# A change to a kernel

A Trainium2 kernel in raw Bass. Each change is traced through the code before it is run; then its result is given, and at the end why.

## The inputs

From the reference program:

~~~python
D_MODEL = 1024
BATCH = 1
SEQ = 512
DEPTH = 2
N_MIXERS = 2
N_GDN_LAYERS = (DEPTH + 1) // 2
N_DIFF_LAYERS = DEPTH // 2
GDN_HEADS = 8
GDN_DK = 128
GDN_DV = 128
GDN_QK = GDN_HEADS * GDN_DK
GDN_V = GDN_HEADS * GDN_DV
GDN_CONV = 4
GDN_CHUNK = 64
GDN_IN = 2 * GDN_QK + 2 * GDN_V + 2 * GDN_HEADS
DIFF_HEADS = 8
DIFF_HD = D_MODEL // (2 * DIFF_HEADS)
DIFF_IN = 3 * D_MODEL
DIFF_Q_BLOCK = 128
ROPE_THETA = 10000.0
FFN_HIDDEN = 2816
FFN_CONV = 3
DEEPNORM_ALPHA = (2.0 * DEPTH) ** 0.25
DEEPNORM_BETA = (8.0 * DEPTH) ** -0.25
LN_EPS = 1e-5
RMS_EPS = 1e-6
kernel_name = "hybrid_gdn_diffattn_convffn_deepnorm"
_drawn_inputs = setup_inputs
def setup_inputs(seed: int = 0) -> dict:
    key = jax.random.key(seed)
    ks = jax.random.split(key, 24)
    f32 = jnp.float32
    nrm = lambda k, shape, s: jax.random.normal(k, shape, f32) * s
    x = jax.random.normal(ks[0], (BATCH, SEQ, D_MODEL), f32)
    offset = jax.random.randint(ks[1], (BATCH, 1), 0, 4096, dtype=jnp.int32)
    positions = offset + jnp.arange(SEQ, dtype=jnp.int32)[None, :]
    ng, nd = N_GDN_LAYERS, N_DIFF_LAYERS
    conv_ch = 2 * GDN_QK + GDN_V
    dt = jnp.exp(jax.random.uniform(ks[2], (ng, GDN_HEADS), f32, math.log(1e-3), math.log(1e-1)))
    return {
        "x": x,
        "positions": positions,
        "gdn_w_in": nrm(ks[3], (ng, D_MODEL, GDN_IN), D_MODEL ** -0.5),
        "gdn_conv_w": nrm(ks[4], (ng, GDN_CONV, conv_ch), GDN_CONV ** -0.5),
        "gdn_a_log": jnp.log(jax.random.uniform(ks[5], (ng, GDN_HEADS), f32, 1.0, 16.0)),
        "gdn_dt_bias": dt + jnp.log(-jnp.expm1(-dt)),
        "gdn_norm_w": 1.0 + nrm(ks[6], (ng, GDN_DV), 0.02),
        "gdn_w_out": nrm(ks[7], (ng, GDN_V, D_MODEL), GDN_V ** -0.5 * DEEPNORM_BETA),
        "diff_w_in": nrm(ks[8], (nd, D_MODEL, DIFF_IN), D_MODEL ** -0.5),
        "diff_lam_q1": nrm(ks[9], (nd, DIFF_HD), 0.1),
        "diff_lam_k1": nrm(ks[10], (nd, DIFF_HD), 0.1),
        "diff_lam_q2": nrm(ks[11], (nd, DIFF_HD), 0.1),
        "diff_lam_k2": nrm(ks[12], (nd, DIFF_HD), 0.1),
        "diff_subln_w": 1.0 + nrm(ks[13], (nd, 2 * DIFF_HD), 0.02),
        "diff_w_out": nrm(ks[14], (nd, D_MODEL, D_MODEL), D_MODEL ** -0.5 * DEEPNORM_BETA),
        "ffn_w_up": nrm(ks[15], (DEPTH, D_MODEL, 2 * FFN_HIDDEN), D_MODEL ** -0.5),
        "ffn_conv_w": nrm(ks[16], (DEPTH, FFN_CONV, 2 * FFN_HIDDEN), FFN_CONV ** -0.5),
        "ffn_conv_b": nrm(ks[17], (DEPTH, 2 * FFN_HIDDEN), 0.01),
        "ffn_w_down": nrm(ks[18], (DEPTH, FFN_HIDDEN, D_MODEL), FFN_HIDDEN ** -0.5 * DEEPNORM_BETA),
        "ln_mix_g": 1.0 + nrm(ks[19], (DEPTH, D_MODEL), 0.02),
        "ln_mix_b": nrm(ks[20], (DEPTH, D_MODEL), 0.01),
        "ln_ffn_g": 1.0 + nrm(ks[21], (DEPTH, D_MODEL), 0.02),
        "ln_ffn_b": nrm(ks[22], (DEPTH, D_MODEL), 0.01),
    }
def setup_inputs(seed=0):
    import zlib
    import numpy as np
    out = dict(_drawn_inputs(seed))
    spreads = {}
    factors = {'gdn_norm_w': 24.165,
     'diff_lam_q1': 34.724,
     'diff_lam_k1': 50.096,
     'diff_lam_k2': 33.04,
     'diff_subln_w': 24.876,
     'ffn_conv_b': 8.0,
     'ln_mix_b': 3.1,
     'ln_ffn_b': 3.054,
     'diff_lam_q2': 8.0}
    for name, (base, spread) in spreads.items():
        noise = np.random.default_rng([zlib.crc32(name.encode()), seed]).standard_normal(out[name].shape)
        drawn = base * np.exp(spread * noise) if base else spread * noise
        out[name] = __import__('jax').numpy.asarray(drawn.astype(out[name].dtype))
    for name, factor in factors.items():
        out[name] = (out[name] * factor).astype(out[name].dtype)
    return out
~~~

## The kernel

This version passes the check below. Parts that the changes do not touch are left out, as marked.

~~~python
from contextlib import ExitStack
import math
import numpy as np
import concourse.bass as bass
from concourse import mybir
F32 = mybir.dt.float32
F32R = mybir.dt.float32r
I32 = mybir.dt.int32
ALU = mybir.AluOpType
ACT = mybir.ActivationFunctionType
AX = mybir.AxisListType
ds = bass.ds
P = 128
T = 512
NT = T // P
D = 1024
KT = D // P
HEADS = 8
PAIRS = HEADS // 2
HD = 64
FFN = 2816
JT = FFN // P
DEPTH = 2
ALPHA = (2.0 * DEPTH) ** 0.25
# ... lines 25 to 31 left out
RAW = 4
LEVELS = [2, 4, 8, 16, 32, 64]
GDN_AHEAD = HEADS - 1
ATT_AHEAD = HEADS - 2
DOWN_PARTS = [(0, 8), (8, 8), (16, 6)]
C_GDN_IN = 0
C_GDN_OUT = C_GDN_IN + 4 * HEADS
# ... lines 39 to 55 left out
BOTH = (0, 1)
def numbered(keys):
    return {k: i + 1 for i, k in enumerate(keys)}, len(keys)
# ... lines 59 to 78 left out
def build(nc, a):
    ctx = ExitStack()
    with ctx:
# ... lines 82 to 85 left out
        xT = sb("xT", [P, KT, T])
# ... lines 87 to 99 left out
        ident = sb("ident", [P, P])
        upto = sb("upto", [P, P])
        after = sb("after", [P, P])
# ... lines 103 to 110 left out
        gdec = sb("gdec", [P, NT, HEADS])
# ... lines 112 to 114 left out
        heads_row = sb("heads_row", [P, 2, HEADS])
        small = sb("small", [P, 16])
        eps = sb("eps", [P, 3])
        lamv = sb("lamv", [P, 4, HD])
# ... lines 119 to 126 left out
        x_in = place("uh0", 0, "x_in", [P, NT, D])
        rows = place("uh", 0, "rows", [P, 5, P])
        w_ab = place("uh", 2, "w_ab", [P, KT, 2 * HEADS])
        pos_i = place("uh", 3, "pos_i", [P, T], I32)
# ... lines 131 to 133 left out
        inv_f = place("uh", 7, "inv_f", [P, 1])
# ... lines 135 to 138 left out
        qT, kT, vT, gT = ([place("y", 4 * e + i, f"{n}T{e}", [P, T]) for e in BOTH] for i, n in enumerate("qkvg"))
# ... lines 140 to 144 left out
        GL, GU, MB, ER, DT, DD, LT, TM, TT, RW, RV, QD = (pair(n, i) for i, n in enumerate(
            ["GL", "GU", "MB", "ER", "DT", "DD", "LT", "TM", "TT", "RW", "RV", "QD"]))
        PB, WN, KD, AT, LM = GL, GU, MB, DT, DD
        S_V = pair("SV", 12, (P, 2, P))
        v_tok = place("y", 0, "v_tok", [P, NT, D])
# ... lines 150 to 163 left out
        bank = [ctx.enter_context(nc.psum_tensor(f"bank{i}", [P, T], F32)) for i in range(8)]
# ... lines 165 to 167 left out
        hi_ready, lo_ready, chunk_done = sem("hi_ready"), sem("lo_ready"), sem("chunk_done")
        bank_read = [sem("bank_read0"), sem("bank_read1")]
        x_loaded, params_loaded, stored = sem("x_loaded"), sem("params_loaded"), sem("stored")
        masks_ready, eps_ready = sem("masks_ready"), sem("eps_ready")
        turned, turned_out = sem("turned"), sem("turned_out")
        x_split = sem("x_split")
        x_hi_ready = sem("x_hi_ready")
        vec_turned, vec_ready = sem("vec_turned"), sem("vec_ready")
        ab_psum, ab_dve, ab_act = sem("ab_psum"), sem("ab_dve"), sem("ab_act")
# ... lines 177 to 187 left out
        def wait_read(eng, r, half_t):
            eng.wait_ge(bank_read[r % 2], half_t + 2)
# ... lines 190 to 206 left out
        w_gdn = a["gdn_w_in"][0]
# ... lines 208 to 210 left out
        def split_hi(act, base, it, r):
            act.wait_ge(raw_loaded[r % RAW], 16 * (base // RAW + it + r // RAW + 1))
            if not (isinstance(it, int) and base + RAW * it + r < 2):
                act.wait_ge(chunk_done, base + RAW * it + r - 1)
            nc.scalar.activation(w_hi[:, r % 2, :], raw[:, r % RAW, :], ACT.Copy).then_inc(hi_ready, 1)
        def split_lo(dve, base, it, r):
            dve.wait_ge(hi_ready, base + RAW * it + r + 1)
            nc.vector.tensor_tensor(w_lo[:, r % 2, :], raw[:, r % RAW, :], w_hi[:, r % 2, :].bitcast(F32),
                                    ALU.subtract).then_inc(lo_ready, 1)
        def products(out, r, k0, n, total, rhs_hi, rhs_lo):
# ... lines 221 to 227 left out
            last.then_inc(chunk_done, 1)
        block = ctx.enter_context(nc.Block())
        @block.sync
        def _(sp):
            def load(base, it, r, src, first=False):
                if not first:
                    sp.wait_ge(lo_ready, base + RAW * it + r - 3)
                nk, nn = src.shape[1], src.shape[2]
                dst = raw[:, r % RAW, 0:nk * nn].rearrange("p (k n) -> p k n", k=nk)
                sp.dma_start(dst, src).then_inc(raw_loaded[r % RAW], 16)
            def load_gdn(it, r, first=False):
                tile = ORDER[r % RAW] * HEADS + r // RAW
                load(C_GDN_IN, 2 * it, r, tile_of(w_gdn, (2 * it + tile) * P), first)
# ... lines 241 to 254 left out
            for i in range(NT):
                sp.dma_start(x_in[:, i, :], a["x"][0, i * P:(i + 1) * P, :]).then_inc(x_loaded, 16)
# ... lines 257 to 264 left out
            with sp.Fori(0, 2) as it:
                for r in range(4):
                    load(C_V, it, r, w_att[r * 2 * P:(r + 1) * 2 * P, ds(2 * D + it * T, T)]
                         .rearrange("(k p) n -> p k n", p=P))
            with sp.Fori(0, PAIRS) as it:
                for r in range(4):
                    load(C_QK, it, r, tile_of(w_att, (r % 2) * D + (2 * it + r // 2) * P))
            load_out(C_ATT_OUT, a["diff_w_out"][0])
            load_up(1)
            load_down(1)
            out_t = yT[:, :, :].rearrange("p k t -> p (k t)").rearrange("p (i d) -> p i d", i=NT)
            for i in range(NT):
                sp.wait_ge(turned_out, 2 * (i + 1))
                sp.dma_start(a["out"][0, i * P:(i + 1) * P, :], out_t[:, i, :]).then_inc(stored, 16)
# ... lines 279 to 308 stand in the diff
                ins.then_inc(masks_ready, 1)
                pool.wait_ge(masks_ready, m[0])
            def select(view, op, fill, base, pattern, cm):
                made(nc.gpsimd.affine_select(out=view, in_=view, compare_op=op, fill=fill, base=base,
                                             pattern=pattern, channel_multiplier=cm))
            made(nc.gpsimd.memset(ident[:, :], 0.0))
            select(ident[:, :], ALU.not_equal, 1.0, 0, [[-1, P]], 1)
            made(nc.gpsimd.memset(ones[:, :], 1.0))
            made(nc.gpsimd.memset(upto[:, :], 1.0))
            select(upto[:, :], ALU.is_ge, 0.0, 0, [[1, P]], -1)
            made(nc.gpsimd.memset(after[:, :], 1.0))
            select(after[:, :], ALU.is_gt, 0.0, 0, [[-1, P]], 1)
            made(nc.gpsimd.memset(mean_d[:, :], 1.0 / D))
            made(nc.gpsimd.memset(mean_h[:, :], 1.0 / P))
            made(nc.gpsimd.memset(level[:, :, :], 0.0))
            for i, s in enumerate([1] + LEVELS):
# ... lines 325 to 337 left out
            assert m[0] == N_MASKS
# ... lines 339 to 342 left out
            pool.wait_ge(ab_dve, AB_DVE)
            pool.wait_ge(x_split, KT)
            pool.wait_ge(vec_ready, 5)
# ... lines 346 to 348 left out
            with pool.Fori(0, PAIRS) as it:
                for e in BOTH:
# ... lines 351 to 354 left out
                    nc.gpsimd.tensor_tensor(GU[e][:, :, :], rep(upto[:, :]), bc(gdec, h), ALU.mult).then_inc(d_pool, 1)
                    nc.gpsimd.tensor_tensor(GL[e][:, :, :], rep(after[:, :]), bc(gdec, h), ALU.mult).then_inc(d_pool, 1)
                    nc.gpsimd.tensor_tensor(MB[e][:, :, :], rep(after[:, :]), bc(beta, h), ALU.mult).then_inc(d_pool, 1)
# ... lines 358 to 362 left out
                    nc.gpsimd.tensor_tensor(DT[e][:, :, :], DT[e][:, :, :], rep(upto[:, :]),
# ... lines 364 to 371 left out
                    nc.gpsimd.tensor_tensor(TT[e][:, :, :], TT[e][:, :, :], rep(ident[:, :]),
# ... lines 373 to 396 left out
            def ln_start(i):
                if i in (0, 2):
                    pool.wait_ge(chunk_done, C_GDN_OUT if i == 0 else C_ATT_OUT)
                else:
                    pool.wait_ge(chunk_done, C_DOWN[i // 2])
# ... lines 402 to 410 left out
                                        ALU.mult).then_inc(rope_pool, 1)
            def take_v(g):
                nc.gpsimd.tensor_copy(vh[:, :, :], v_tok[:, :, ds(g * P, P)]).then_inc(v_head, 1)
            rope_cos(0, 0)
            rope_cos(0, 1)
            take_v(0)
            with pool.Fori(0, HEADS - 1) as h:
                for kind in range(2):
                    rope_cos(h + 1, kind)
                pool.wait_ge(t_pe, 1 + TP_N * h + TP["pv"])
                take_v(h + 1)
            ln_start(2)
# ... lines 423 to 436 stand in the diff
            act.wait_ge(ab_dve, 3)
            nc.scalar.activation(z, z, ACT.Exp, scale=-1.0).then_inc(ab_act, 1)
            nc.scalar.activation(ab[:, 1, :, HEADS:], b_in, ACT.Exp, scale=-1.0).then_inc(ab_act, 1)
            act.wait_ge(ab_act, 1)
            nc.scalar.activation(z, z, ACT.Ln, bias=ones[:, 0:1]).then_inc(ab_act, 1)
            nc.scalar.activation(heads_row[:, 0, :], heads_row[:, 0, :], ACT.Exp).then_inc(ab_act, 1)
            act.wait_ge(ab_psum, 6)
            nc.scalar.activation(bege[:, :, :], bank[2][:, 64:96].rearrange("p (n h) -> p n h", n=NT),
                                 ACT.Exp).then_inc(ab_act, 1)
            nc.scalar.activation(kdecs[:, :, :], bank[2][:, 96:128].rearrange("p (n h) -> p n h", n=NT),
                                 ACT.Exp).then_inc(ab_act, 1)
            act.wait_ge(lam_dve, 2)
            nc.scalar.activation(small[:, 2:4], small[:, 0:2], ACT.Exp).then_inc(lam_act, 1)
            for i, t in enumerate((sin, cos)):
                act.wait_ge(rope_dve, 2 + 8 * (i + 1))
                nc.scalar.activation(t[:, :], t[:, :], ACT.Sin).then_inc(rope_act, 1)
            def tap(h, r):
                act.wait_ge(chunk_done, 4 * h + r + 1)
                act.wait_ge(in_act, 1 + IA_N * h + (IA["q silu"] if r == 3 else 0))
                nc.scalar.activation(scr[:, r % 2, :], bank[r % 2][:, :], ACT.Copy,
                                     scale=gcw(3, (r - 1) * 8 + h)).then_inc(in_act, 1)
            def silu(h, e, r):
                dst = (qT, kT, vT)[r - 1][e]
                wait_read(act, r, 2 * h + r // 2)
                nc.scalar.activation(dst[:, :], scr[:, r % 2, :], ACT.Silu).then_inc(in_act, 1)
                if r < 3:
                    act.wait_ge(in_act, 1 + IA_N * h + IA["qk"[r - 1] + " silu"])
                    nc.scalar.activation(sq_qk[r - 1][:, :], dst[:, :], ACT.Square).then_inc(in_act, 1)
            def norm_ln(h, e, i):
                act.wait_ge(in_sums, 2 * h + i + 1)
                nc.scalar.activation(sq_qk[i][:, :], X(e, i)[:, :], ACT.Ln, bias=bias_rms).then_inc(in_act, 1)
# ... lines 468 to 476 stand in the diff
                def pe(name):
                    act.wait_ge(d_pe, 1 + h * PE_N + PE_AT[name])
                for src, i, dst in (("er", 2, ER), ("d", 0, DD), ("dT", 1, DT)):
                    pe(src)
                    nc.scalar.activation(dst[e][:, :, :], v3(X(e, i)), ACT.Exp).then_inc(d_act, 1)
                silu(h, e, 3)
                pe("lt")
                nc.scalar.activation(LT[e][:, :, :], v3(X(e, 0)), ACT.Copy).then_inc(d_act, 1)
                if more:
                    split_hi(act, C_GDN_IN, h, 6)
                    gate(h + 1, 1 - e)
                    split_hi(act, C_GDN_IN, h, 7)
                    tap(h + 1, 1)
                    silu(h + 1, 1 - e, 1)
                    split_hi(act, C_GDN_IN, h, 8)
                    tap(h + 1, 2)
                pe("v0")
                nc.scalar.activation(S_V[e][:, 1, :], X(e, 1)[:, 0:P], ACT.Copy).then_inc(d_act, 1)
                pe("w")
                nc.scalar.activation(WN[e][:, :, :], v3(X(e, 0)), ACT.Copy, scale=-1.0).then_inc(d_act, 1)
                if more:
                    silu(h + 1, 1 - e, 2)
                for n in range(1, NT):
                    pe(f"v{n}")
                    nc.scalar.activation(S_V[e][:, 1, :], X(e, 1)[:, n * P:(n + 1) * P], ACT.Copy).then_inc(d_act, 1)
                    if more and n < 3:
                        norm_ln(h + 1, 1 - e, n - 1)
                pe("o")
                nc.scalar.activation(PB[e][:, :, :].rearrange("p n t -> p (n t)"), X(e, 2)[:, :],
                                     ACT.Square).then_inc(d_act, 1)
                if more:
                    split_hi(act, C_GDN_IN, h, 9)
                    tap(h + 1, 3)
                rms = LT[e][:, :, :].rearrange("p n t -> p (n t)")
                pe("ms")
                nc.scalar.activation(rms, X(e, 0)[:, :], ACT.Ln, bias=bias_rms).then_inc(d_act, 1)
                if more:
                    norm_exp(h + 1, 0)
# ... lines 515 to 522 stand in the diff
            split_hi(act, C_GDN_IN, 0, 4)
            tap(0, 2)
            silu(0, 0, 2)
            norm_ln(0, 0, 0)
            norm_ln(0, 0, 1)
            split_hi(act, C_GDN_IN, 0, 5)
            tap(0, 3)
            norm_exp(0, 0)
            norm_exp(0, 1)
            with act.Fori(0, PAIRS - 1) as it:
                for e in BOTH:
                    step(2 * it + e, e, True)
            step(HEADS - 2, 0, True)
            step(HEADS - 1, 1, False)
            def out_tiles(i, base, parts):
                n = len(parts)
                last = base + KT * n == CHUNKS
                def body(it):
                    for r in range(4 * n):
                        if not (last and isinstance(it, int) and it == 1 and r + 2 >= 4 * n):
                            split_hi(act, base, n * it, r + 2)
# ... lines 544 to 556 left out
            def norm(i):
# ... lines 558 to 561 left out
                nc.scalar.activation(scr[:, 0, :], bank[6][:, :], ACT.Copy).then_inc(ln_act, 1)
                for m in range(KT):
                    act.wait_ge(ln_dve, LN_N * i + LN["x", m])
                    nc.scalar.activation(xT[:, m, :], yT[:, m, :], ACT.Identity, bias=ln_b(i, m),
                                         scale=ln_g(i, m)).then_inc(x_hi_ready, 1)
                    if i < 2 * DEPTH - 1:
                        act.wait_ge(x_hi_ready, 2 * KT * (i + 1) + 2 * m + 1)
                        nc.scalar.activation(x_hi[:, m, :], xT[:, m, :], ACT.Copy).then_inc(x_hi_ready, 1)
            def ffn(l):
                with act.Fori(0, JT // 2) as it:
                    for r in range(4):
                        s, gate = r // 2, r % 2 == 0
                        p = JT * l + 2 * it + s
                        split_hi(act, C_UP[l], it, r + 2)
                        acc = (acc_a if gate else acc_b)[:, s, :]
                        t = 2 * it + s + (0 if gate else JT)
                        act.wait_ge(chunk_done, C_UP[l] + 4 * it + r + 1)
                        nc.scalar.activation(acc, bank[r % 2][:, :], ACT.Identity, bias=fcb(l, t),
                                             scale=fcw(l, 2, t)).then_inc(f_act, 1)
                        if gate:
                            wait_read(act, 0, T_UP[l] // 2 + 2 * it + s)
                            nc.scalar.activation(acc, acc, ACT.Silu).then_inc(f_act, 1)
                        else:
                            act.wait_ge(f_dve, 1 + 4 * p + 3)
                            nc.scalar.activation(u_hi[:, ds(2 * it + s, 1), :].rearrange("p a t -> p (a t)"), acc,
                                                 ACT.Copy).then_inc(f_act, 1)
# ... lines 588 to 592 left out
            with act.Fori(0, 2) as it:
                for r in range(4):
                    split_hi(act, C_V, it, r + 2)
                act.wait_ge(chunk_done, C_V + 4 * it + 4)
                for tb in range(NT):
                    nc.scalar.activation(v_tok[:, tb, ds(it * T, T)], bank[2 + tb][:, :], ACT.Copy).then_inc(v_out, 1)
            def take(g, kind):
                act.wait_ge(chunk_done, C_QK + 2 * g + kind + 1)
                if not (isinstance(g, int) and g == 0):
                    act.wait_ge(rope_pool, 2 * g + kind - 1)
                nc.scalar.activation(qk_raw[kind][:, :], bank[kind][:, :], ACT.Copy,
                                     scale=(HD ** -0.5 if kind == 0 else 1.0)).then_inc(bank_read[kind], 1)
            def step(it, r):
# ... lines 606 to 614 left out
                def turned_p(qb):
                    W = (qb + 1) * P
                    act.wait_ge(t_pe, 1 + h * TP_N + TP["turn", qb])
                    nc.scalar.activation(PTs[qb % 2][:, 0:W], bank[2][:, 0:W], ACT.Copy).then_inc(t_act, 1)
                exps(0)
                exps(1)
                split_hi(act, C_QK, it, 2 * r + 3)
# ... lines 622 to 625 left out
                if more:
                    take(h + 1, 0)
                    split_hi(act, C_QK, it, 2 * r + 4)
# ... lines 629 to 638 left out
            split_hi(act, C_QK, 0, 2)
# ... lines 640 to 645 left out
            out_tiles(2, C_ATT_OUT, [0])
            norm(2)
            ffn(1)
            out_tiles(3, C_DOWN[1], DOWN_PARTS)
            norm(3)
        @block.vector
        def _(dve):
            nc.vector.memset(eps[:, 0:1], RMS_EPS)
            nc.vector.memset(eps[:, 2:3], RMS_EPS * SMALL * SMALL)
            nc.vector.memset(small[:, :], 0.0)
            for i, s in enumerate([*bank_read, in_act, in_dve, d_pe, d_dve, d_act, d_pool, f_act, f_dve, v_out,
                                   t_pe, t_dve, t_act, rope_head]):
# ... lines 658 to 669 stand in the diff
                nc.vector.tensor_copy(vec[:, i, 0:nr], bank[3 + i][:, 0:nr]).then_inc(vec_ready, 1)
            dve.wait_ge(params_loaded, 16 * N_PARAMS)
            dve.wait_ge(ab_psum, 4)
            nc.vector.tensor_copy(ab[:, 0, :, :], bank[2][:, 0:64].rearrange("p (n h) -> p n h", n=NT)).then_inc(ab_dve, 1)
            dve.wait_ge(ab_dve, 1)
            a_in, z = ab[:, 0, :, 0:HEADS], ab[:, 1, :, 0:HEADS]
            row = heads_row[:, 1, :].unsqueeze(1).to_broadcast([P, NT, HEADS])
            nc.vector.tensor_tensor(a_in, a_in, row, ALU.add).then_inc(ab_dve, 1)
            dve.wait_ge(ab_dve, 2)
            nc.vector.scalar_tensor_tensor(z, a_in, -1.0, a_in, ALU.mult, ALU.max).then_inc(ab_dve, 1)
            nc.vector.tensor_scalar(a_in, a_in, 0.0, None, ALU.max).then_inc(ab_dve, 1)
            dve.wait_ge(ab_act, 2)
            nc.vector.tensor_scalar(ab[:, 1, :, HEADS:], ab[:, 1, :, HEADS:], 1.0, None, ALU.add).then_inc(ab_dve, 1)
            dve.wait_ge(ab_dve, 5)
            nc.vector.reciprocal(beta[:, :, :], ab[:, 1, :, HEADS:]).then_inc(ab_dve, 1)
            dve.wait_ge(ab_act, 4)
            nc.vector.tensor_tensor(a_in, a_in, z, ALU.add).then_inc(ab_dve, 1)
            dve.wait_ge(ab_dve, 7)
            nc.vector.scalar_tensor_tensor(gdec[:, :, :], a_in, -1.0,
                                           heads_row[:, 0, :].unsqueeze(1).to_broadcast([P, NT, HEADS]),
                                           ALU.mult, ALU.mult).then_inc(ab_dve, 1)
            dve.wait_ge(ab_act, 6)
            nc.vector.tensor_tensor(bege[:, :, :], bege[:, :, :], beta[:, :, :], ALU.mult).then_inc(ab_dve, 1)
            for i in range(2):
                ins = nc.vector.tensor_tensor(lamp[:, i, :], lamv[:, 2 * i, :], lamv[:, 2 * i + 1, :], ALU.mult)
            ins.then_inc(lam_dve, 1)
# ... lines 696 to 701 left out
            dve.wait_ge(vec_ready, 5)
            nc.vector.tensor_scalar(att_w, att_nw, 1.0 - LAM_INIT, None, ALU.mult).then_inc(lam_dve, 1)
            nc.vector.tensor_copy(ang[:, :], pos_i[:, :]).then_inc(rope_dve, 1)
            dve.wait_ge(rope_dve, 1)
            nc.vector.tensor_scalar(ang[:, :], ang[:, :], inv_f[:, 0:1], None, ALU.mult).then_inc(rope_dve, 1)
            k = 2
            for t, shift in ((sin, 0.0), (cos, 0.25)):
# ... lines 709 to 712 left out
                src = ang
                for i, part in enumerate(two_pi_parts()):
                    dve.wait_ge(rope_dve, k + 2 + i)
                    nc.vector.scalar_tensor_tensor(t[:, :], turns[:, :], -part, src[:, :], ALU.mult,
                                                   ALU.add).then_inc(rope_dve, 1)
                    src = t
# ... lines 719 to 723 left out
            def tap(h, r, j):
# ... lines 725 to 730 left out
                ins = nc.vector.scalar_tensor_tensor(acc[:, sh:T], bank[r % 2][:, 0:T - sh], gcw(3 - sh, i * 8 + h),
                                                     acc[:, sh:T], ALU.mult, ALU.add)
                ins.then_inc(in_dve if j < 2 else bank_read[r % 2], 1)
            def norms(h, e):
                for i, name in enumerate("qk"):
# ... lines 736 to 739 left out
            def step(h, e, more):
# ... lines 741 to 768 left out
                nc.vector.tensor_tensor(TM[e][:, :, :], TM[e][:, :, :], rep(ident[:, :]), ALU.add).then_inc(d_dve, 1)
# ... lines 770 to 777 left out
                if more:
                    split_lo(dve, C_GDN_IN, h, 6)
                masked(0)
                added(0)
                if more:
                    split_lo(dve, C_GDN_IN, h, 7)
# ... lines 784 to 797 left out
                if more:
                    split_lo(dve, C_GDN_IN, h, 8)
# ... lines 800 to 813 left out
                if more:
                    split_lo(dve, C_GDN_IN, h, 9)
                    for j in range(3):
                        tap(h + 1, 3, j)
                    norms(h + 1, 1 - e)
                out, slot = TM[e][:, :, :].rearrange("p n t -> p (n t)"), ds(h, 1)
                u = u_hi[:, slot, :].rearrange("p a t -> p (a t)")
                dve.wait_ge(d_act, 1 + h * ACT_N + ACT_AT["rms"])
                nc.vector.tensor_tensor(TM[e][:, :, :], v3(X(e, 2)), LT[e][:, :, :], ALU.mult).then_inc(d_dve, 1)
                own("o1")
                nc.vector.scalar_tensor_tensor(out, out, gdn_nw, gT[e][:, :], ALU.mult, ALU.mult).then_inc(d_dve, 1)
                own("og")
                nc.vector.tensor_copy(u, out).then_inc(d_dve, 1)
# ... lines 827 to 833 stand in the diff
            split_lo(dve, C_GDN_IN, 0, 4)
            for j in range(3):
                tap(0, 2, j)
            split_lo(dve, C_GDN_IN, 0, 5)
            for j in range(3):
                tap(0, 3, j)
            norms(0, 0)
            with dve.Fori(0, PAIRS - 1) as it:
                for e in BOTH:
                    step(2 * it + e, e, True)
            step(HEADS - 2, 0, True)
            step(HEADS - 1, 1, False)
            def out_tiles(i, base, parts):
                n = len(parts)
                last = base + KT * n == CHUNKS
                def body(it):
                    for r in range(4 * n):
                        if not (last and isinstance(it, int) and it == 1 and r + 2 >= 4 * n):
                            split_lo(dve, base, n * it, r + 2)
                        if r % n == n - 1:
                            m = r // n
                            dve.wait_ge(chunk_done, base + 4 * n * it + r + 1)
                            slot = ds(4 * it + m, 1)
                            nc.vector.scalar_tensor_tensor(
                                yT[:, slot, :].rearrange("p a t -> p (a t)"),
                                xT[:, slot, :].rearrange("p a t -> p (a t)"), ALPHA, bank[m % 2][:, :],
                                ALU.mult, ALU.add).then_inc(bank_read[m % 2], 1)
# ... lines 861 to 866 left out
            def norm(i):
                def own(*key):
                    dve.wait_ge(ln_dve, LN_N * i + LN[key if len(key) > 1 else key[0]])
                def lo(m):
                    if i < 2 * DEPTH - 1:
                        dve.wait_ge(x_hi_ready, 2 * KT * (i + 1) + 2 * m + 2)
                        nc.vector.tensor_tensor(x_lo[:, m, :], xT[:, m, :], x_hi[:, m, :].bitcast(F32),
                                                ALU.subtract).then_inc(x_split, 1)
# ... lines 875 to 887 left out
                nc.vector.tensor_tensor(scr[:, 1, :].rearrange("p (n t) -> p n t", n=NT),
                                        ident[:, :].unsqueeze(1).to_broadcast([P, NT, P]),
# ... lines 890 to 904 left out
            def ffn(l):
                with dve.Fori(0, JT // 2) as it:
                    for r in range(4):
                        s, gate = r // 2, r % 2 == 0
                        p = JT * l + 2 * it + s
                        split_lo(dve, C_UP[l], it, r + 2)
                        acc = (acc_a if gate else acc_b)[:, s, :]
                        t = 2 * it + s + (0 if gate else JT)
                        n0 = 4 * p + (0 if gate else 1)
                        dve.wait_ge(f_act, 1 + 4 * p + (1 if gate else 3))
# ... lines 915 to 917 left out
                        nc.vector.scalar_tensor_tensor(acc[:, 2:T], bank[r % 2][:, 0:T - 2], fcw(l, 0, t),
                                                       acc[:, 2:T], ALU.mult,
                                                       ALU.add).then_inc(bank_read[r % 2], 1)
                        if not gate:
# ... lines 922 to 933 left out
            with dve.Fori(0, 2) as it:
                for r in range(4):
                    split_lo(dve, C_V, it, r + 2)
            for c in range(2):
                nc.vector.memset(qz[c][P // 2 * (1 - c):P // 2 * (2 - c), :], 0.0)
            split_lo(dve, C_QK, 0, 2)
# ... lines 940 to 973 left out
            def step(it, r):
# ... lines 975 to 1003 left out
                split_lo(dve, C_QK, it, 2 * r + 3)
# ... lines 1005 to 1010 left out
                if more:
                    split_lo(dve, C_QK, it, 2 * r + 4)
# ... lines 1013 to 1039 left out
            ffn(1)
            out_tiles(3, C_DOWN[1], DOWN_PARTS)
            norm(3)
            out_t = yT[:, :, :].rearrange("p k t -> p (k t)").rearrange("p (i d) -> p i d", i=NT)
            for i in range(NT):
                for half in range(2):
                    j = 2 * i + half
                    dve.wait_ge(turned, KT + j + 1)
                    nc.vector.tensor_copy(out_t[:, i, half * T:(half + 1) * T],
                                          bank[j % 2][:, :]).then_inc(turned_out, 1)
        @block.tensor
        def _(pe):
            pe.wait_ge(masks_ready, 2)
            pe.wait_ge(x_loaded, 16 * NT)
            for m in range(KT):
                if m >= 2:
                    pe.wait_ge(x_hi_ready, 2 * (m - 2) + 1)
                for i in range(NT):
# ... lines 1058 to 1081 stand in the diff
                    pe.wait_ge(bank_read[t % 2], it_tile + 1)
                products(bank[t % 2][:, :], r, k0, n, total, hi, lo)
            def block_products(b, k, rhs_hi, rhs_lo, last):
                hi, lo = (w[:, b, k * P:(k + 1) * P] for w in (w_hi, w_lo))
                out = bank[b][:, :]
                nc.tensor.matmul(out, hi, rhs_hi[:, k, :], start=(k == 0), stop=False)
                nc.tensor.matmul(out, hi, rhs_lo[:, k, :], start=False, stop=False)
                ins = nc.tensor.matmul(out, lo, rhs_hi[:, k, :], start=False, stop=last)
                if last:
                    ins.then_inc(chunk_done, 1)
            def out_ahead(base, t0, ahead, p0, p1):
                for p in range(p0, min(p1, 2 * ahead)):
                    m, k = p // ahead, p % ahead
                    if k == 0:
                        pe.wait_ge(lo_ready, base + m + 1)
                        pe.wait_ge(bank_read[m], t0 // 2 + 1)
                    block_products(m, k, u_hi, u_lo, False)
            def project(h, p0, p1):
                for p in range(p0, p1):
                    r, k = p // KT, p % KT
                    if k == 0:
                        pe.wait_ge(lo_ready, 4 * h + r + 1)
                        pe.wait_ge(bank_read[r % 2], 2 * h + r // 2 + 1)
                    block_products(r % 2, k, x_hi, x_lo, k == KT - 1)
            def square_sum(h, e, i):
                pe.wait_ge(in_act, 1 + IA_N * h + IA["qk"[i] + " sq"])
                nc.tensor.matmul(X(e, i)[:, :], ones[:, :], sq_qk[i][:, :], start=True, stop=True).then_inc(in_sums, 1)
            def step(h, e, more):
                def dve(name):
                    pe.wait_ge(d_dve, D_DVE0 + h * DVE_N + DVE_AT[name])
                def act(name):
                    pe.wait_ge(d_act, 1 + h * ACT_N + ACT_AT[name])
                def pool(name):
                    pe.wait_ge(d_pool, 1 + h * POOL_N + POOL_AT[name])
                def fill(p0, p1):
# ... lines 1117 to 1123 stand in the diff
                    for n in range(NT):
                        out = X(e, i)[:, n * P:(n + 1) * P]
                        if turn:
                            ins = nc.tensor.transpose(out, lhsT(n), ident[:, :])
                        else:
                            ins = nc.tensor.matmul(out, lhsT(n), rhs(n), start=True, stop=True)
                    ins.then_inc(d_pe, 1)
                def at(t):
                    return lambda n: t[e][:, n, :]
                def cols(t):
                    return lambda n: t[e][:, n * P:(n + 1) * P]
                pool("GU")
# ... lines 1136 to 1140 left out
                nc.tensor.matmul(X(e, 0)[:, :], upto[:, :], GL[e][:, :, :].rearrange("p n t -> p (n t)"),
                                 start=True, stop=True).then_inc(d_pe, 1)
                pe.wait_ge(in_act, 1 + IA_N * h + IA["k ln"])
                four(1, at(GL), lambda n: upto[:, :])
# ... lines 1145 to 1161 left out
                for i, s in enumerate(LEVELS):
# ... lines 1163 to 1182 left out
                S, V = S_V[e][:, 0, :], S_V[e][:, 1, :]
                for n in range(NT):
                    c = slice(n * P, (n + 1) * P)
                    ins = nc.tensor.matmul(X(e, 1)[:, c], TT[e][:, n, :], RV[e][:, n, :], start=True, stop=(n == 0))
                    if n > 0:
                        dve(f"S{n - 1}")
                        ins = nc.tensor.matmul(X(e, 1)[:, c], WN[e][:, n, :], S, start=False, stop=True)
                    ins.then_inc(d_pe, 1)
# ... lines 1191 to 1197 left out
                        nc.tensor.matmul(X(e, 2)[:, c], S, QD[e][:, n, :], start=True, stop=False)
                    act(f"v{n}")
                    if n < NT - 1:
                        nc.tensor.matmul(X(e, 0)[:, c], KD[e][:, n, :], V, start=True, stop=True)
                    nc.tensor.matmul(X(e, 2)[:, c], V, AT[e][:, n, :], start=(n == 0), stop=True).then_inc(d_pe, 1)
                    if n < NT - 1:
                        fill(p, p + 1)
                        p += 1
                    if more and n == 1:
                        square_sum(h + 1, 1 - e, 1)
                assert p == 4 * KT
# ... lines 1209 to 1215 stand in the diff
            with pe.Fori(0, PAIRS - 1) as it:
                for e in BOTH:
                    step(2 * it + e, e, True)
            step(HEADS - 2, 0, True)
            step(HEADS - 1, 1, False)
            def out_tiles(i, base, t0, parts, total, ahead=0):
                n = len(parts)
                def body(it):
                    for r in range(4 * n):
                        k0, nk = parts[r % n]
                        m = r // n
# ... lines 1227 to 1240 left out
                for j, rest in enumerate((yT[:, t, :], sq_ln[:, t % 2, :])):
                    if j == 1:
                        pe.wait_ge(sq_ready, KT * (i + 1))
                    for b in range(NT):
                        c, out = slice(b * P, (b + 1) * P), bank[7][:, NT * j + b:NT * j + b + 1]
                        nc.tensor.matmul(out, sums[:, j, c], mean_d[:, 0:1], start=True, stop=False)
                        ins = nc.tensor.matmul(out, rest[:, c], mean_d[:, 0:1], start=False, stop=True)
                ins.then_inc(ln_psum, 1)
# ... lines 1249 to 1251 left out
            def ffn(l):
                for k in range(KT):
                    pe.wait_ge(x_split, KT * (2 * l + 1) + k + 1)
                    for b in range(2):
                        if k == 0:
                            pe.wait_ge(lo_ready, C_UP[l] + b + 1)
                            pe.wait_ge(bank_read[b], T_UP[l] // 2 + 1)
# ... lines 1259 to 1265 left out
            out_tiles(0, C_GDN_OUT, T_GDN_OUT, [(0, KT)], KT, GDN_AHEAD)
            ffn(0)
            out_tiles(1, C_DOWN[0], T_DOWN[0], DOWN_PARTS, JT)
            with pe.Fori(0, 2) as it:
                for r in range(4):
# ... lines 1271 to 1273 left out
                    for k in range(2):
                        kk = 2 * r + k
                        pe.wait_ge(x_split, KT * 2 + kk + 1)
                        for tb in range(NT):
# ... lines 1278 to 1283 left out
                            ins = nc.tensor.matmul(out, x_lo[:, kk, tok], hi[:, k, :], start=False,
                                                   stop=(kk == KT - 1))
                    ins.then_inc(chunk_done, 1)
            def project_qk(g, p0, p1):
                for p in range(p0, p1):
                    kind, k = p // KT, p % KT
                    if k == 0:
                        pe.wait_ge(lo_ready, C_QK + 2 * g + kind + 1)
                        pe.wait_ge(bank_read[kind], T_QK // 2 + g + 1)
# ... lines 1293 to 1297 left out
            def step(it, r):
# ... lines 1299 to 1304 left out
                def fill(p0, p1):
                    if last:
                        out_ahead(C_ATT_OUT, T_ATT_OUT, ATT_AHEAD, p0, p1)
                    else:
                        project_qk(h + 1, p0, p1)
                def scores(qb):
# ... lines 1311 to 1313 left out
                    for c in range(2):
                        b = bank[4 + 2 * (qb % 2) + c]
                        nc.tensor.matmul(b[:, 0:W], qz[c][:, qb * P:W], kr[:, 0:W], start=True, stop=False)
                        nc.tensor.matmul(b[:, qb * P:W], ident[:, :], causal[:, :], start=False,
                                         stop=True).then_inc(t_pe, 1)
                def turn(qb):
# ... lines 1320 to 1322 left out
                    for kb_ in range(qb + 1):
                        c = slice(kb_ * P, (kb_ + 1) * P)
                        ins = nc.tensor.transpose(bank[2][:, c], Pm[qb % 2][:, c], ident[:, :])
                    ins.then_inc(t_pe, 1)
                def values(qb):
                    act("PT", qb)
                    for kb_ in range(qb + 1):
                        ins = nc.tensor.matmul(bank[3][:, qb * P:(qb + 1) * P], vh[:, kb_, :],
                                               PTs[qb % 2][:, kb_ * P:(kb_ + 1) * P], start=(kb_ == 0),
                                               stop=(kb_ == qb))
                    if qb == NT - 1:
                        ins.then_inc(t_pe, 1)
# ... lines 1335 to 1376 left out
            for i in range(NT):
                for half in range(2):
# ... lines 1379 to 1381 left out
                    if i == 0:
                        pe.wait_ge(x_hi_ready, 2 * KT * 4 + 4 * (half + 1))
                    for m in range(4):
                        ins = nc.tensor.transpose(bank[j % 2][:, m * P:(m + 1) * P],
                                                  xT[:, 4 * half + m, i * P:(i + 1) * P], ident[:, :])
                    ins.then_inc(turned, 1)
# ... lines 1388 to 1398 left out
VEC_ROWS = [122, 120, 88, 88, 96]
N_PARAMS = 1 + DEPTH * 8 + 2 + 4 + 2 + 1 + 1 + 4
N_MASKS = 2 + 1 + 2 + 2 + 2 + 1 + 3 * 7 + 2 + 2 + 3
# ... lines 1402 to 1407 left out
INPUTS = ["x", "positions", "gdn_w_in", "gdn_conv_w", "gdn_a_log", "gdn_dt_bias", "gdn_norm_w", "gdn_w_out",
          "diff_w_in", "diff_lam_q1", "diff_lam_k1", "diff_lam_q2", "diff_lam_k2", "diff_subln_w", "diff_w_out",
          "ffn_w_up", "ffn_conv_w", "ffn_conv_b", "ffn_w_down", "ln_mix_g", "ln_mix_b", "ln_ffn_g", "ln_ffn_b"]
def kernel(**inputs):
# ... lines 1412 to 1416 left out
    arrays["inv_freq"] = np.ascontiguousarray(np.tile(freq, 4)[:, None])
    aps = {n: nc.dram_tensor(f"in_{n}", v.shape, mybir.dt.from_np(v.dtype), kind="ExternalInput").ap()
           for n, v in arrays.items()}
    aps["out"] = nc.dram_tensor("out_x", (1, T, D), F32, kind="ExternalOutput").ap()
# ... lines 1421 to 1423 left out
~~~

## The check

Each version is built for the chip and then run in the instruction-level simulator with its race detector on. The run must end, and the outputs must be finite and agree with the reference within bounds. A version can fail by a data race, a semaphore race, a deadlock, NaN or inf, wrong values, a read of memory that it has not written, or a refusal by the build. The simulator fills memory that was never written with NaN and refuses most reads of bytes that still belong to an earlier tile.

## Change 1, to the kernel above

~~~diff
--- before.py
+++ after.py
@@ -279,30 +279,6 @@
             sp.wait_ge(stored, 16 * NT)
         @block.gpsimd
         def _(pool):
-            n = [0]
-            def param(dst, src):
-                nc.gpsimd.dma_start(dst, src).then_inc(params_loaded, 16)
-                n[0] += 1
-            param(w_ab[:, :, :], w_gdn[:, 4 * D:4 * D + 2 * HEADS].rearrange("(k p) n -> p k n", p=P))
-            for l in range(DEPTH):
-                for j in range(2):
-                    param(rows[44 * j:44 * j + 44, l, :], a["ffn_conv_w"][l, j].rearrange("(t p) -> t p", p=P))
-                param(rows[44 * l:44 * l + 44, 2, :], a["ffn_conv_w"][l, 2].rearrange("(t p) -> t p", p=P))
-                param(rows[44 * l:44 * l + 44, 3, :], a["ffn_conv_b"][l].rearrange("(t p) -> t p", p=P))
-                for i, (g, b) in enumerate((("ln_mix_g", "ln_mix_b"), ("ln_ffn_g", "ln_ffn_b"))):
-                    param(rows[88 + 8 * l:96 + 8 * l, i, :], a[g][l].rearrange("(t p) -> t p", p=P))
-                    param(rows[104 + 8 * l:112 + 8 * l, i, :], a[b][l].rearrange("(t p) -> t p", p=P))
-            param(rows[120:121, 0, :], a["gdn_norm_w"])
-            param(rows[121:122, 0, :], a["diff_subln_w"])
-            for j in range(4):
-                param(rows[24 * j:24 * j + 24, 4, :], a["gdn_conv_w"][0, j].rearrange("(t p) -> t p", p=P))
-            param(heads_row[:, 0, :], a["gdn_a_log"][0].partition_broadcast(P))
-            param(heads_row[:, 1, :], a["gdn_dt_bias"][0].partition_broadcast(P))
-            param(pos_i[:, :], a["positions"][0].partition_broadcast(P))
-            param(inv_f[:, :], a["inv_freq"])
-            for i, v in enumerate(("diff_lam_q1", "diff_lam_k1", "diff_lam_q2", "diff_lam_k2")):
-                param(lamv[:, i, :], a[v][0].partition_broadcast(P))
-            assert n[0] == N_PARAMS
             m = [0]
             def made(ins):
                 m[0] += 1
@@ -423,14 +399,43 @@
             ln_start(3)
         @block.scalar
         def _(act):
+            n = [0]
+            def param(dst, src):
+                nc.scalar.dma_start(dst, src).then_inc(params_loaded, 16)
+                n[0] += 1
+            param(w_ab[:, :, :], w_gdn[:, 4 * D:4 * D + 2 * HEADS].rearrange("(k p) n -> p k n", p=P))
+            for l in range(DEPTH):
+                for j in range(2):
+                    param(rows[44 * j:44 * j + 44, l, :], a["ffn_conv_w"][l, j].rearrange("(t p) -> t p", p=P))
+                param(rows[44 * l:44 * l + 44, 2, :], a["ffn_conv_w"][l, 2].rearrange("(t p) -> t p", p=P))
+                param(rows[44 * l:44 * l + 44, 3, :], a["ffn_conv_b"][l].rearrange("(t p) -> t p", p=P))
+                for i, (g, b) in enumerate((("ln_mix_g", "ln_mix_b"), ("ln_ffn_g", "ln_ffn_b"))):
+                    param(rows[88 + 8 * l:96 + 8 * l, i, :], a[g][l].rearrange("(t p) -> t p", p=P))
+                    param(rows[104 + 8 * l:112 + 8 * l, i, :], a[b][l].rearrange("(t p) -> t p", p=P))
+            param(rows[120:121, 0, :], a["gdn_norm_w"])
+            param(rows[121:122, 0, :], a["diff_subln_w"])
+            for j in range(4):
+                param(rows[24 * j:24 * j + 24, 4, :], a["gdn_conv_w"][0, j].rearrange("(t p) -> t p", p=P))
+            param(heads_row[:, 0, :], a["gdn_a_log"][0].partition_broadcast(P))
+            param(heads_row[:, 1, :], a["gdn_dt_bias"][0].partition_broadcast(P))
+            param(pos_i[:, :], a["positions"][0].partition_broadcast(P))
+            param(inv_f[:, :], a["inv_freq"])
+            for i, v in enumerate(("diff_lam_q1", "diff_lam_k1", "diff_lam_q2", "diff_lam_k2")):
+                param(lamv[:, i, :], a[v][0].partition_broadcast(P))
+            assert n[0] == N_PARAMS
             act.wait_ge(eps_ready, 1)
+            for r in range(2):
+                split_hi(act, 0, 0, r)
             for m in range(KT):
                 act.wait_ge(turned, m + 1)
                 nc.scalar.activation(xT[:, m, :], bank[m % 2][:, :], ACT.Copy).then_inc(x_hi_ready, 1)
                 act.wait_ge(x_hi_ready, 2 * m + 1)
                 nc.scalar.activation(x_hi[:, m, :], xT[:, m, :], ACT.Copy).then_inc(x_hi_ready, 1)
-            for r in range(2):
-                split_hi(act, 0, 0, r)
+            def gate(h, e):
+                act.wait_ge(chunk_done, 4 * h + 1)
+                nc.scalar.activation(gT[e][:, :], bank[0][:, :], ACT.Silu).then_inc(bank_read[0], 1)
+            split_hi(act, C_GDN_IN, 0, 2)
+            gate(0, 0)
             act.wait_ge(masks_ready, N_MASKS)
             act.wait_ge(params_loaded, 16 * N_PARAMS)
             z, b_in = ab[:, 1, :, 0:HEADS], ab[:, 0, :, HEADS:]
@@ -468,9 +473,6 @@
             def norm_exp(h, i):
                 act.wait_ge(in_act, 1 + IA_N * h + IA["qk"[i] + " ln"])
                 nc.scalar.activation(sq_qk[i][:, :], sq_qk[i][:, :], ACT.Exp, scale=-0.5).then_inc(in_act, 1)
-            def gate(h, e):
-                act.wait_ge(chunk_done, 4 * h + 1)
-                nc.scalar.activation(gT[e][:, :], bank[0][:, :], ACT.Silu).then_inc(bank_read[0], 1)
             def step(h, e, more):
                 def v3(b):
                     return b[:, :].rearrange("p (n t) -> p n t", n=NT)
@@ -515,8 +517,6 @@
                     norm_exp(h + 1, 1)
                 act.wait_ge(d_act, 1 + h * ACT_N + ACT_AT["ln"])
                 nc.scalar.activation(rms, rms, ACT.Exp, scale=-0.5).then_inc(d_act, 1)
-            split_hi(act, C_GDN_IN, 0, 2)
-            gate(0, 0)
             split_hi(act, C_GDN_IN, 0, 3)
             tap(0, 1)
             silu(0, 0, 1)
@@ -658,12 +658,13 @@
                 start = D_DVE0 if s is d_dve else R_DVE0 if s is rope_head else 1 + NT if s is v_out else 1
                 nc.vector.memset(scr[:, 0, i:i + 1], 0.0).then_inc(s, start)
             nc.vector.memset(eps[:, 1:2], LN_EPS).then_inc(eps_ready, 1)
+            for r in range(2):
+                split_lo(dve, 0, 0, r)
             for m in range(KT):
                 dve.wait_ge(x_hi_ready, 2 * m + 2)
                 nc.vector.tensor_tensor(x_lo[:, m, :], xT[:, m, :], x_hi[:, m, :].bitcast(F32),
                                         ALU.subtract).then_inc(x_split, 1)
-            for r in range(2):
-                split_lo(dve, 0, 0, r)
+            split_lo(dve, 0, 0, 2)
             for i in range(5):
                 dve.wait_ge(vec_turned, i + 1)
                 nr = VEC_ROWS[i]
@@ -827,7 +828,6 @@
                 own("hi")
                 nc.vector.tensor_tensor(u_lo[:, slot, :].rearrange("p a t -> p (a t)"), out, u.bitcast(F32),
                                         ALU.subtract).then_inc(d_dve, 1)
-            split_lo(dve, C_GDN_IN, 0, 2)
             split_lo(dve, C_GDN_IN, 0, 3)
             for j in range(3):
                 tap(0, 1, j)
@@ -1058,24 +1058,6 @@
                     ins = nc.tensor.transpose(bank[m % 2][:, i * P:(i + 1) * P], x_in[:, i, m * P:(m + 1) * P],
                                               ident[:, :])
                 ins.then_inc(turned, 1)
-            pe.wait_ge(params_loaded, 16 * N_PARAMS)
-            for i in range(5):
-                nr = VEC_ROWS[i]
-                nc.tensor.transpose(bank[3 + i][:, 0:nr], rows[0:nr, i, :], ident[0:nr, 0:nr]).then_inc(vec_turned, 1)
-            pe.wait_ge(x_hi_ready, 2 * KT)
-            for i in range(NT):
-                for k in range(KT):
-                    ins = nc.tensor.matmul(bank[2][:, 16 * i:16 * i + 16], xT[:, k, i * P:(i + 1) * P], w_ab[:, k, :],
-                                           start=(k == 0), stop=(k == KT - 1))
-                ins.then_inc(ab_psum, 1)
-            pe.wait_ge(masks_ready, N_MASKS)
-            pe.wait_ge(ab_dve, 8)
-            g = gdec[:, :, :].rearrange("p n h -> p (n h)")
-            nc.tensor.matmul(bank[2][:, 64:96], upto[:, :], g, start=True, stop=True).then_inc(ab_psum, 1)
-            nc.tensor.matmul(bank[2][:, 96:128], after[:, :], g, start=True, stop=True).then_inc(ab_psum, 1)
-            pe.wait_ge(x_split, KT)
-            pe.wait_ge(ab_act, 6)
-            pe.wait_ge(vec_ready, 5)
             def tile(base, it4, it_tile, r, t, k0=0, n=KT, total=KT, hi=x_hi, lo=x_lo):
                 pe.wait_ge(lo_ready, base + RAW * it4 + r + 1)
                 if k0 == 0:
@@ -1117,7 +1099,7 @@
                     if more:
                         project(h + 1, p0, p1)
                     else:
-                        if p0 == 0:
+                        if p0 <= GDN_AHEAD - 1 < p1:
                             pe.wait_ge(d_dve, D_DVE0 + h * DVE_N)
                         out_ahead(C_GDN_OUT, T_GDN_OUT, GDN_AHEAD, p0, p1)
                 def four(i, lhsT, rhs, turn=False):
@@ -1209,7 +1191,28 @@
                 act("sq")
                 nc.tensor.matmul(X(e, 0)[:, :], mean_h[:, :], PB[e][:, :, :].rearrange("p n t -> p (n t)"),
                                  start=True, stop=True).then_inc(d_pe, 1)
-            project(0, 0, 3 * KT)
+            for k in range(KT):
+                pe.wait_ge(x_split, k + 1)
+                project(0, k, k + 1)
+            pe.wait_ge(params_loaded, 16 * N_PARAMS)
+            for i in range(5):
+                nr = VEC_ROWS[i]
+                nc.tensor.transpose(bank[3 + i][:, 0:nr], rows[0:nr, i, :], ident[0:nr, 0:nr]).then_inc(vec_turned, 1)
+            pe.wait_ge(x_hi_ready, 2 * KT)
+            for i in range(NT):
+                for k in range(KT):
+                    ins = nc.tensor.matmul(bank[2][:, 16 * i:16 * i + 16], xT[:, k, i * P:(i + 1) * P], w_ab[:, k, :],
+                                           start=(k == 0), stop=(k == KT - 1))
+                ins.then_inc(ab_psum, 1)
+            project(0, KT, 2 * KT)
+            pe.wait_ge(masks_ready, N_MASKS)
+            pe.wait_ge(ab_dve, 8)
+            g = gdec[:, :, :].rearrange("p n h -> p (n h)")
+            nc.tensor.matmul(bank[2][:, 64:96], upto[:, :], g, start=True, stop=True).then_inc(ab_psum, 1)
+            nc.tensor.matmul(bank[2][:, 96:128], after[:, :], g, start=True, stop=True).then_inc(ab_psum, 1)
+            project(0, 2 * KT, 3 * KT)
+            pe.wait_ge(ab_act, 6)
+            pe.wait_ge(vec_ready, 5)
             square_sum(0, 0, 0)
             project(0, 3 * KT, 4 * KT)
             square_sum(0, 0, 1)
~~~

### Trace

**Step 1. The diff, hunk by hunk.**
- gpsimd: the `param` DMAs into `rows`, `w_ab`, `heads_row`, `pos_i`, `inv_f` and `lamv` leave this queue.
- scalar: the same DMAs now go through `nc.scalar.dma_start`. `split_hi(act, 0, 0, r)` for r = 0, 1 moves ahead of the `xT` loop. `gate` is defined earlier. `split_hi(act, C_GDN_IN, 0, 2)` and `gate(0, 0)` run before the parameter waits.
- vector: `split_lo` for r = 0, 1 moves ahead of the `x_lo` loop, and r = 2 follows directly after that loop.
- tensor: the parameter, `ab` and `gdec` work on banks 2 to 7 moves behind or between parts of `project(0, ...)`. The first part runs per k behind `x_split`, k + 1.
- tensor `fill`: the wait on `d_dve` now applies when `p0 <= GDN_AHEAD - 1 < p1`.

**Step 2. Parameter DMAs on the scalar queue.** The count is 1 + 2·(2+1+1+4) + 2 + 4 + 2 + 1 + 1 + 4 = 31. `N_PARAMS` is 1 + 16 + 2 + 4 + 2 + 1 + 1 + 4 = 31, so the assert holds. The Trainium skill's page on DMA bandwidth and descriptors ties casts, accumulates and indirect transfers to GpSimd. These are plain copies, and `pos_i` is `I32` like its int32 source. All consumers wait for `16 * N_PARAMS`, which is the full total, so completion order among the DMAs does not matter. The operands are legal.

**Step 3. Do the early weight splits have inputs?** `split_hi` r = 0 waits `raw_loaded[0]` ≥ 16 and r = 1 waits `raw_loaded[1]` ≥ 16. Both skip `chunk_done` because base + r < 2. `split_lo` waits `hi_ready` ≥ 1 and ≥ 2. The order of the first loads on the sync queue is in omitted lines, but a `first` load has no wait. A later `load` for r = 4 waits `lo_ready` ≥ 1, which now comes sooner. Neither split needs x, so no cycle is seen.

**Step 4. Is there a circular wait through chunk 0?** ACT finishes m = 0..7, then `split_hi` r = 2 waits `chunk_done` ≥ 1. PE reaches that after `project(0, 7, 8)`, which needs `x_split` ≥ 8. DVE supplies it in its loop from `x_hi_ready` ≥ 16, supplied by the ACT loop. DVE's `split_lo` r = 2 comes after that loop. `gate(0, 0)` waits `chunk_done` ≥ 1, and its increment takes `bank_read[0]` to 2. Later `project(0, 2*KT, 3*KT)` waits `lo_ready` ≥ 3 and `bank_read[0]` ≥ 2·0 + 2//2 + 1 = 2, both supplied without need of anything PE has yet to do. The chain closes without a deadlock.

**Step 5. Waits that went with the removed PE block.** Before the change, these stood between the transposes and `project(0, 0, 3 * KT)`:
- `params_loaded`, 16·31
- `x_hi_ready`, 2·KT = 16
- `masks_ready` and `ab_dve`, 8
- `x_split`, KT = 8
- `ab_act` 6, `vec_ready` 5

Now the only wait before the first product, apart from those inside `project`, is `pe.wait_ge(x_split, k + 1)`, that is 1. Question: does anything else keep PE off banks 0 and 1, which the transposes use?

**Step 6. The last transposes by hand.** The transposes write `bank[m % 2]`.
- m = 0, 1: no reader wait.
- m = 2: waits `x_hi_ready` ≥ 1, ACT's read of bank 0 for m = 0.
- m = 6: waits ≥ 9, ACT's read of bank 0 for m = 4. It writes bank 0 and increments `turned` to 7.
- m = 7: waits ≥ 11, ACT's read of bank 1 for m = 5. It writes bank 1 and increments `turned` to 8.

ACT's read for m = 6 is `activation(xT[:, 6, :], bank[0][:, :], ...)`. It starts after `turned` ≥ 7 and its completion raises `x_hi_ready` to 13. No PE wait through m = 7 asks for 13.

**Step 7. The first product.** k = 0 runs `pe.wait_ge(x_split, 1)`, then in `project` p = 0: r = 0, k = 0, `lo_ready` ≥ 1 and `bank_read[0]` ≥ 1. Who supplies each?
- `x_split` = 1: DVE after `x_hi_ready` ≥ 2, which is only m = 0 of ACT's loop.
- `lo_ready` = 1: `split_lo(dve, 0, 0, 0)`, now ahead of the x loop, tied only to `hi_ready` ≥ 1, which ACT raises before its m = 0.
- `bank_read[0]` = 1: the `scr` memset at DVE's start.

Then `block_products(0, 0, ...)` issues `matmul(bank[0], ..., start=True)`, writing all 512 columns of bank 0. Nothing among these three values implies `x_hi_ready` ≥ 13. PE's highest observed value is 11, reached before the transposes of m = 7. ACT's m = 6 read of bank 0 and this write are therefore unordered.

**Step 8. Could ACT's progress imply it indirectly?** ACT at value 11 has finished the bank read of m = 5. It must still run its `x_hi` copy of m = 5, then the `xT` copy of m = 6. PE meanwhile has four transposes of m = 7 before writing bank 0, so ACT's 512-wide read very likely is still pending or in flight. The waits k = 1..7 come after bank 0 has been overwritten; k = 6 would bring ≥ 14, too late. The Trainium skill's PSUM page says that a TensorE write and a ScalarE read on one bank and quadrant at once raise a collision, and requires guarding by bank. The suspicion stands: a PSUM race, which could also put product data into `xT[:, 6, :]`.

**Step 9. Bank 1.** ACT's m = 7 read raises 15. `project(0, KT, 2*KT)` comes after `pe.wait_ge(x_hi_ready, 2 * KT)`, and that wait of 16 orders bank 1.

**Step 10. Banks 2 to 7 and the early gate.** The vector transposes use banks 3 to 7, after `params_loaded`. The `ab` sums use bank 2 after the wait for 16. `gate` reads bank 0 after `chunk_done` ≥ 1 and writes `gT[0]`. The bank 0 product for r = 2 waits for its `bank_read[0]`. No new fault is found here. `square_sum(0, 0, 0)` still sits after `ab_act` 6 and `vec_ready` 5.

**Step 11. The `fill` wait.** `GDN_AHEAD` is 7. `out_ahead` reads `u_hi` and `u_lo` slot k = p % 7. Slot 6 is first read at p = 6, and the call containing 6 waits `D_DVE0 + 7 * DVE_N`, head 6's last DVE increment. Slots 0 to 5 belong to heads up to 5. PE's `d_dve` waits in step 6 ask for values past head 5's total, so those slots are ordered.

**Step 12. Weighing.** Only step 7 gives a fault: bank 0, transpose m = 6 read by ACT against the first projection matmul, unordered on every schedule. It comes near the kernel's start, before anything else changed could fail. The race detector is expected to report it ahead of any value comparison.

Verdict before the run: it fails with a data race (chance of passing: 4 in 100).

### Result

The version failed with a data race.

~~~text
PsumBankConflict: PSUM bank conflict (core 0): PE WRITE(bank0) and the earlier Activation READ(bank0) both use PSUM bank 0, partitions 0-31, and nothing orders them: the earlier instruction is Activation instruction #46 and engine PE is only synchronized with Activation instructions through #44.
Prior Instruction I-1305 : ACT Activation wait:S[turned]>=7 out=[dt.float32@xT_set+3072:[[4096, 128], [1, 512]]] in=[dt.float32@bank0_set:[[512, 128], [1, 512]], 0, 1, 0] func=ActivationFunctionType.Copy  update:S[x_hi_ready]++1
Current Instruction I-5158 :  PE Matmult wait:S[bank_read0]>=1 out=[dt.float32@bank0_set:[[512, 128], [1, 512]]] in=[dt.float32r@x_hi_set:[[4096, 128], [1, 512]], dt.float32r@w_hi_set:[[2048, 128], [1, 128]]] start_tensor_calc=True stop_tensor_calc=False tile_size=(128, 128) tile_position=(0, 0) 
~~~

## Why change 1 failed

Another version passed the same check. Against the failing version:

~~~diff
--- before.py
+++ after.py
@@ -428,7 +428,7 @@
                 split_hi(act, 0, 0, r)
             for m in range(KT):
                 act.wait_ge(turned, m + 1)
-                nc.scalar.activation(xT[:, m, :], bank[m % 2][:, :], ACT.Copy).then_inc(x_hi_ready, 1)
+                nc.scalar.activation(xT[:, m, :], bank[2 + m % 6][:, :], ACT.Copy).then_inc(x_hi_ready, 1)
                 act.wait_ge(x_hi_ready, 2 * m + 1)
                 nc.scalar.activation(x_hi[:, m, :], xT[:, m, :], ACT.Copy).then_inc(x_hi_ready, 1)
             def gate(h, e):
@@ -1052,10 +1052,10 @@
             pe.wait_ge(masks_ready, 2)
             pe.wait_ge(x_loaded, 16 * NT)
             for m in range(KT):
-                if m >= 2:
-                    pe.wait_ge(x_hi_ready, 2 * (m - 2) + 1)
+                if m >= 6:
+                    pe.wait_ge(x_hi_ready, 2 * (m - 6) + 1)
                 for i in range(NT):
-                    ins = nc.tensor.transpose(bank[m % 2][:, i * P:(i + 1) * P], x_in[:, i, m * P:(m + 1) * P],
+                    ins = nc.tensor.transpose(bank[2 + m % 6][:, i * P:(i + 1) * P], x_in[:, i, m * P:(m + 1) * P],
                                               ident[:, :])
                 ins.then_inc(turned, 1)
             def tile(base, it4, it_tile, r, t, k0=0, n=KT, total=KT, hi=x_hi, lo=x_lo):
~~~

The old order held PE behind `pe.wait_ge(x_hi_ready, 2 * KT)` and `pe.wait_ge(x_split, KT)` before any projection. The change puts `project(0, k, k + 1)` behind `x_split`, k + 1, and raises `lo_ready` before the x loop.

The transposes for m = 7 wait for `x_hi_ready` ≥ 2·5 + 1 = 11, ACT's m = 5 read, instruction #44. ACT's m = 6 read of bank 0 (I-1305, `turned` ≥ 7, output at 6·512 = 3072) is #46 and raises 13. For k = 0, `x_split` ≥ 1 implies only `x_hi_ready` ≥ 2, and `bank_read[0]` ≥ 1 comes from the start memset. Matmul I-5158 may therefore write bank 0 while ACT still reads it.

The repair moves the transposes and ACT's read to `bank[2 + m % 6]`. Bank reuse at m = 6, 7 waits for 1 and 3, the reads of m = 0, 1. Banks 2 to 7, bank 2 with the m = 6 read among them, are next written after the wait for `x_split` ≥ 8, which implies `x_hi_ready` ≥ 16. The order is real, so the race is cured.

The deciding rule is the skill's PSUM page: a TensorE write and a ScalarE read need ordering by bank × quadrant. An overlap on a chip gives a collision error and wrong reads, and a late read would take product data into `xT`. This was not run on a chip.

The trace in hindsight. The forecast was right. Steps 6 and 7 decided it: they name the m = 6 read of bank 0, PE's last observed value of 11 and the first product matmul, and the message confirms this exact pair (#46 unordered, #44 the last one synchronized). Recounted: 31 parameter DMAs, the waits 9 and 11, the `bank_read[0]` value 2, and 14 for k = 6 all hold. The timing remark in step 8, "very likely is still pending or in flight", was a guess, and the verdict did not need it. Step 3 noted that the order of the first loads stands in omitted lines. The passing version keeps the rest of the change, so the DMAs on the scalar queue, the early `gate` and the narrowed `fill` wait pass the check too.

To carry over. When a matmul moves ahead of a full-count wait, list every earlier reader of its PSUM bank and check that a remaining wait reaches the last reader's semaphore value, not merely the value that makes the operands ready.
